# MoE stage: scatter of expert outputs delayed by a second tile, and a reordered start of the expert weight loads

A Trainium2 kernel in raw Bass, reviewed for correctness before it was run.

## The reference

~~~python
import math
import jax, jax.numpy as jnp
from jax import lax
import numpy as np
D_MODEL = 1024
BATCH = 1
SEQ = 1024
DEPTH = 2
N_MIXERS = 2
N_ATTN_LAYERS = (DEPTH + 1) // 2
N_POOL_LAYERS = DEPTH // 2
EPS = 1e-6
HEAD_DIM = 64
N_HEADS = D_MODEL // (2 * HEAD_DIM)
ATTN_WIDTH = N_HEADS * 2 * HEAD_DIM
Q_BLOCK = 128
NUM_BUCKETS = 32
MAX_EXACT = NUM_BUCKETS // 2
MAX_DISTANCE = 128
POOL_WINDOWS = (2, 4, 8, 16)
N_POOL_GROUPS = len(POOL_WINDOWS)
GROUP_WIDTH = D_MODEL // N_POOL_GROUPS
N_EXPERT_GROUPS = 4
EXPERTS_PER_GROUP = 8
N_EXPERTS = N_EXPERT_GROUPS * EXPERTS_PER_GROUP
TOP_K = 2
EXPERT_FF = D_MODEL // 2
EXPERT_BLOCK = 128
kernel_name = "hybrid_diffattn_pool_hmoe"
def rms_norm(x, gain):
    xf = x.astype(jnp.float32)
    y = xf * lax.rsqrt(jnp.mean(xf * xf, axis=-1, keepdims=True) + EPS)
    return (y * gain.astype(jnp.float32)).astype(x.dtype)
def rel_bucket(dist):
    n = jnp.maximum(dist, 0)
    nf = jnp.maximum(n, 1).astype(jnp.float32)
    large = MAX_EXACT + (jnp.log(nf / MAX_EXACT) / math.log(MAX_DISTANCE / MAX_EXACT)
                         * (NUM_BUCKETS - MAX_EXACT)).astype(jnp.int32)
    large = jnp.minimum(large, NUM_BUCKETS - 1)
    return jnp.where(n < MAX_EXACT, n, large)
def diff_attention(h, w_qkv, q_gain, k_gain, lq1, lk1, lq2, lk2, subln_gain, w_o, rel_bias, lambda_init):
    B, S, _ = h.shape
    qkv = h @ w_qkv
    q, k, v = jnp.split(qkv, 3, axis=-1)
    q = rms_norm(q.reshape(B, S, N_HEADS, 2, HEAD_DIM), q_gain) * (HEAD_DIM ** -0.5)
    k = rms_norm(k.reshape(B, S, N_HEADS, 2, HEAD_DIM), k_gain)
    v = v.reshape(B, S, N_HEADS, 2 * HEAD_DIM)
    lam = (jnp.exp(jnp.sum(lq1.astype(jnp.float32) * lk1.astype(jnp.float32)))
           - jnp.exp(jnp.sum(lq2.astype(jnp.float32) * lk2.astype(jnp.float32))) + lambda_init)
    n_blk = S // Q_BLOCK
    qb = q.reshape(B, n_blk, Q_BLOCK, N_HEADS, 2, HEAD_DIM).transpose(1, 0, 2, 3, 4, 5)
    k_pos = jnp.arange(S)
    def one_block(args):
        qi, bi = args
        q_pos = bi * Q_BLOCK + jnp.arange(Q_BLOCK)
        dist = q_pos[:, None] - k_pos[None, :]
        bias = rel_bias.astype(jnp.float32)[rel_bucket(dist)].transpose(2, 0, 1)
        logits = jnp.einsum('bqhcd,bkhcd->bhcqk', qi, k).astype(jnp.float32) + bias[None, :, None]
        logits = jnp.where((dist >= 0)[None, None, None], logits, -jnp.inf)
        p = jax.nn.softmax(logits, axis=-1)
        a = p[:, :, 0] - lam * p[:, :, 1]
        return jnp.einsum('bhqk,bkhe->bqhe', a.astype(v.dtype), v)
    o = lax.map(one_block, (qb, jnp.arange(n_blk)))
    o = o.transpose(1, 0, 2, 3, 4).reshape(B, S, N_HEADS, 2 * HEAD_DIM)
    o = rms_norm(o, subln_gain) * (1.0 - lambda_init)
    return o.reshape(B, S, ATTN_WIDTH) @ w_o
def multiscale_pool(h, w_in, w_group, w_out, scale):
    B, S, _ = h.shape
    u = (h @ w_in).reshape(B, S, N_POOL_GROUPS, GROUP_WIDTH)
    uf = u.astype(jnp.float32)
    csum = jnp.cumsum(uf, axis=1)
    pos1 = jnp.arange(1, S + 1)
    outs = []
    for g, w in enumerate(POOL_WINDOWS):
        c = csum[:, :, g]
        shifted = jnp.pad(c, ((0, 0), (w, 0), (0, 0)))[:, :S]
        cnt = jnp.minimum(pos1, w).astype(jnp.float32)[None, :, None]
        outs.append((c - shifted) / cnt - uf[:, :, g])
    pooled = jnp.stack(outs, axis=2).astype(h.dtype)
    mixed = jnp.einsum('bsgc,gce->bsge', pooled, w_group).reshape(B, S, D_MODEL)
    return (mixed @ w_out) * scale
def routed_experts(xf, expert, weight, w_gate, w_up, w_down):
    T, D = xf.shape
    A = T * TOP_K
    e_flat = expert.reshape(A)
    tok = jnp.arange(A, dtype=jnp.int32) // TOP_K
    wt = weight.reshape(A)
    order = jnp.argsort(e_flat)
    e_sorted = e_flat[order]
    counts = jnp.bincount(e_flat, length=N_EXPERTS)
    padded = (counts + EXPERT_BLOCK - 1) // EXPERT_BLOCK * EXPERT_BLOCK
    pad_end = jnp.cumsum(padded)
    pad_start = pad_end - padded
    start = jnp.cumsum(counts) - counts
    dest = pad_start[e_sorted] + jnp.arange(A) - start[e_sorted]
    n_blocks = -(-A // EXPERT_BLOCK) + N_EXPERTS
    P = n_blocks * EXPERT_BLOCK
    slot_tok = jnp.full((P,), T, jnp.int32).at[dest].set(tok[order])
    slot_w = jnp.zeros((P,), jnp.float32).at[dest].set(wt[order])
    block_expert = jnp.minimum(
        jnp.searchsorted(pad_end, jnp.arange(n_blocks) * EXPERT_BLOCK, side='right'), N_EXPERTS - 1)
    x_pad = jnp.concatenate([xf, jnp.zeros((1, D), xf.dtype)], axis=0)
    xb = x_pad[slot_tok].reshape(n_blocks, EXPERT_BLOCK, D)
    def expert_block(args):
        xe, e = args
        return (jax.nn.silu(xe @ w_gate[e]) * (xe @ w_up[e])) @ w_down[e]
    yb = lax.map(expert_block, (xb, block_expert)).reshape(P, D)
    out = jnp.zeros((T + 1, D), jnp.float32).at[slot_tok].add(yb.astype(jnp.float32) * slot_w[:, None])
    return out[:T].astype(xf.dtype)
def hier_moe(h, wg1, bg1, wg2, bg2, w_gate, w_up, w_down):
    B, S, D = h.shape
    T = B * S
    xf = h.reshape(T, D)
    g_prob = jax.nn.softmax((xf @ wg1).astype(jnp.float32) + bg1.astype(jnp.float32), axis=-1)
    gp, gidx = lax.top_k(g_prob, 1)
    e_logit = ((xf @ wg2).astype(jnp.float32) + bg2.astype(jnp.float32)).reshape(T, N_EXPERT_GROUPS, EXPERTS_PER_GROUP)
    e_sel = jnp.take_along_axis(e_logit, gidx[:, :, None], axis=1)[:, 0]
    ev, eidx = lax.top_k(e_sel, TOP_K)
    weight = jax.nn.softmax(ev, axis=-1) * gp
    expert = gidx * EXPERTS_PER_GROUP + eidx
    return routed_experts(xf, expert, weight, w_gate, w_up, w_down).reshape(B, S, D)
def setup_inputs(seed: int = 0) -> dict:
    key = jax.random.key(seed)
    ks = jax.random.split(key, 32)
    f32 = jnp.float32
    nrm = lambda k, shp, s: jax.random.normal(k, shp, f32) * s
    nA, nP, L = N_ATTN_LAYERS, N_POOL_LAYERS, DEPTH
    return {
        "x": nrm(ks[0], (BATCH, SEQ, D_MODEL), 1.0),
        "rel_bias": nrm(ks[1], (NUM_BUCKETS, N_HEADS), 0.5),
        "attn_norm": 1.0 + nrm(ks[2], (nA, D_MODEL), 0.05),
        "w_qkv": nrm(ks[3], (nA, D_MODEL, 3 * ATTN_WIDTH), D_MODEL ** -0.5),
        "q_gain": 1.0 + nrm(ks[4], (nA, HEAD_DIM), 0.05),
        "k_gain": 1.0 + nrm(ks[5], (nA, HEAD_DIM), 0.05),
        "lambda_q1": nrm(ks[6], (nA, HEAD_DIM), 0.1),
        "lambda_k1": nrm(ks[7], (nA, HEAD_DIM), 0.1),
        "lambda_q2": nrm(ks[8], (nA, HEAD_DIM), 0.1),
        "lambda_k2": nrm(ks[9], (nA, HEAD_DIM), 0.1),
        "subln_gain": 1.0 + nrm(ks[10], (nA, 2 * HEAD_DIM), 0.05),
        "w_o": nrm(ks[11], (nA, ATTN_WIDTH, D_MODEL), ATTN_WIDTH ** -0.5),
        "pool_norm": 1.0 + nrm(ks[12], (nP, D_MODEL), 0.05),
        "pool_w_in": nrm(ks[13], (nP, D_MODEL, D_MODEL), D_MODEL ** -0.5),
        "pool_w_group": nrm(ks[14], (nP, N_POOL_GROUPS, GROUP_WIDTH, GROUP_WIDTH), GROUP_WIDTH ** -0.5),
        "pool_w_out": nrm(ks[15], (nP, D_MODEL, D_MODEL), D_MODEL ** -0.5),
        "pool_scale": 1.0 + nrm(ks[16], (nP, D_MODEL), 0.1),
        "ffn_norm": 1.0 + nrm(ks[17], (L, D_MODEL), 0.05),
        "router_group_w": nrm(ks[18], (L, D_MODEL, N_EXPERT_GROUPS), D_MODEL ** -0.5),
        "router_group_b": nrm(ks[19], (L, N_EXPERT_GROUPS), 0.01),
        "router_expert_w": nrm(ks[20], (L, D_MODEL, N_EXPERTS), D_MODEL ** -0.5),
        "router_expert_b": nrm(ks[21], (L, N_EXPERTS), 0.01),
        "w_gate": nrm(ks[22], (L, N_EXPERTS, D_MODEL, EXPERT_FF), D_MODEL ** -0.5),
        "w_up": nrm(ks[23], (L, N_EXPERTS, D_MODEL, EXPERT_FF), D_MODEL ** -0.5),
        "w_down": nrm(ks[24], (L, N_EXPERTS, EXPERT_FF, D_MODEL), EXPERT_FF ** -0.5),
    }
def reference(x, rel_bias, attn_norm, w_qkv, q_gain, k_gain, lambda_q1, lambda_k1, lambda_q2, lambda_k2,
              subln_gain, w_o, pool_norm, pool_w_in, pool_w_group, pool_w_out, pool_scale,
              ffn_norm, router_group_w, router_group_b, router_expert_w, router_expert_b,
              w_gate, w_up, w_down):
    for i in range(DEPTH):
        j = i // N_MIXERS
        if i % N_MIXERS == 0:
            lambda_init = 0.8 - 0.6 * math.exp(-0.3 * i)
            h = rms_norm(x, attn_norm[j])
            x = x + diff_attention(h, w_qkv[j], q_gain[j], k_gain[j], lambda_q1[j], lambda_k1[j],
                                   lambda_q2[j], lambda_k2[j], subln_gain[j], w_o[j], rel_bias, lambda_init)
        else:
            h = rms_norm(x, pool_norm[j])
            x = x + multiscale_pool(h, pool_w_in[j], pool_w_group[j], pool_w_out[j], pool_scale[j])
        h = rms_norm(x, ffn_norm[i])
        x = x + hier_moe(h, router_group_w[i], router_group_b[i], router_expert_w[i], router_expert_b[i],
                         w_gate[i], w_up[i], w_down[i])
    return x
_drawn_inputs = setup_inputs
def setup_inputs(seed=0):
    import zlib
    import numpy as np
    out = dict(_drawn_inputs(seed))
    spreads = {}
    factors = {'lambda_k2': 3.072, 'router_group_b': 3.118, 'router_expert_b': 3.358}
    for name, (base, spread) in spreads.items():
        noise = np.random.default_rng([zlib.crc32(name.encode()), seed]).standard_normal(out[name].shape)
        drawn = base * np.exp(spread * noise) if base else spread * noise
        out[name] = __import__('jax').numpy.asarray(drawn.astype(out[name].dtype))
    for name, factor in factors.items():
        out[name] = (out[name] * factor).astype(out[name].dtype)
    return out
~~~

## The kernel before

This version passed the check below.

Parts that the change does not touch are left out, as marked.

~~~python
import math
from contextlib import ExitStack
import numpy as np
import concourse.bass as bass
from concourse import mybir
D = 1024
S = 1024
P = 128
NT = S // P
KD = D // P
HEADS = 8
HD = 64
WINDOWS = (2, 4, 8, 16)
PAD = max(WINDOWS)
GROUPS, PER_GROUP = 4, 8
NE = GROUPS * PER_GROUP
FF = D // 2
KF = FF // P
BANK = 512
EPS = 1e-6
LAMBDA_INIT = 0.8 - 0.6 * math.exp(-0.3 * 0)
BIG = 3.0e38
MASKED = -1.0e30
IDX0 = 64.0
NO_SLOT = 1 << 20
BUCKETS = 32
RING = 3
LINE = 3 * P - 1
# ... lines 29 to 35 left out
C_END = C_FLIP + P
# ... lines 37 to 60 left out
def hybrid_trunk_kernel(nc, t, out):
    f32, i32 = mybir.dt.float32, mybir.dt.int32
    ALU, ACT, AX = mybir.AluOpType, mybir.ActivationFunctionType, mybir.AxisListType
    ds = bass.ds
    ctx = ExitStack()
    with ctx:
        def sb(name, shape, dt=f32):
            return ctx.enter_context(nc.sbuf_tensor(name, shape, dt))
        def sem(name):
            return ctx.enter_context(nc.semaphore(name))
        def dram(name, shape, dt=f32):
            return nc.dram_tensor(name, shape, dt, kind="Internal")
        def row_of(ap, n, offset=0):
            return bass.AP(tensor=ap.tensor, offset=offset, ap=[[0, P], [1, n]])
        line_dram = dram("bias_line", (HEADS, LINE + 1))
# ... lines 76 to 133 left out
        b_router = view(E0 + 2496, GROUPS + NE)
        slot_all = view(E0 + 4096, NT, NE, dt=i32)
        gather_all = view(E0 + 4352, NT, NE, dt=i32)
        no_slots = view(E0 + 4608, 256, dt=i32)
        w_in = view(R2, KD, D)
        w_out = view(R2 + 8192, KD, D)
        UW = PAD + S
# ... lines 141 to 145 left out
        mixedT = view(R1, KD, S)
        const = sb("const", [P, C_END])
        ident, tri = const[:, C_IDENT:C_IDENT + P], const[:, C_TRI:C_TRI + P]
        assignment = sb("assignment", [P, 2 * NT], i32)
        gains = sb("gains", [P, 4, KD])
        qk_gain = sb("qk_gain", [P, 4])
        sub_gain = sb("sub_gain", [P, 1])
        small = sb("small", [P, 88])
        eps_t = small[:, 0:1]
        neg_lam = small[:, 1:2]
# ... lines 156 to 159 left out
        rsum = small[:, 40:44].rearrange("p (a b) -> p a b", a=2)
        coef = small[:, 44:46]
        x_ssq, x_std, x_rstd = small[:, 64:72], small[:, 72:80], small[:, 80:88]
        ones = sb("ones", [P, P])
        t8 = sb("t8", [P, 12, NT])
        gate_w = sb("gate_w", [P, NT, 2])
        dest = sb("dest", [P, NT, 2], i32)
        counts = sb("counts", [P, 4, NE])
        meta = sb("meta", [1, NE, 4], i32)
        total = sb("total", [1, 1], i32)
        gather_now = sb("gather_now", [P, 1], i32)
        scatter_now = sb("scatter_now", [P, 1], i32)
        scatter_next = sb("scatter_next", [P, 1], i32)
        psum = ctx.enter_context(nc.psum_tensor("psum", [P, 8 * BANK], f32))
        def bank(b, n=1):
            return psum[:, BANK * b:BANK * (b + n)]
        phase_done = sem("phase_done")
        x_in = [sem(f"x_in{j}") for j in range(4)]
        params_in, rel_in = sem("params_in"), sem("rel_in")
        rel_zeroed, line_psum, line_sb, line_stored, strip_in = (
            sem(n) for n in ("rel_zeroed", "line_psum", "line_sb", "line_stored", "strip_in"))
        strip_turned, strip_kept = sem("strip_turned"), sem("strip_kept")
        lam_sums, lam_exp = sem("lam_sums"), sem("lam_exp")
        dve_link, act_link = sem("dve_link"), sem("act_link")
        norm_ssq, norm_std = sem("norm_ssq"), sem("norm_std")
# ... lines 185 to 187 left out
        NORMS = ["attn", "ffn0", "pool", "ffn1"]
        PAIRS = NT // 2
# ... lines 190 to 202 left out
        mixer_mm, mixer_scaled, mixer_added = sem("mixer_mm"), sem("mixer_scaled"), sem("mixer_added")
        router_in, table_cleared, clear_ready, act_in, act_out, masks, ranks, dests, tabled, table_in, lists = (
            sem(n) for n in ("router_in", "table_cleared", "clear_ready", "act_in", "act_out", "masks", "ranks",
                             "dests", "tabled", "table_in", "lists"))
        stored = [sem(f"stored{b}") for b in range(2)]
        logits = [sem(f"logits{b}") for b in range(2)]
        biased = [sem(f"biased{b}") for b in range(2)]
        w_in_sem = [[sem(f"w{k}_in{b}") for b in range(RING)] for k in range(3)]
        pair_in = [sem(f"pair_in{b}") for b in range(2)]
        pair_used = [sem(f"pair_used{b}") for b in range(2)]
        sum_link = sem("sum_link")
        class Moe:
            def __init__(self, l):
                def s(n):
                    return sem(f"moe{l}_{n}")
                self.pool_link = s("pool_link")
                self.rows_in, self.turned, self.xT_kept = s("rows_in"), s("turned"), s("xT_kept")
                self.gate_up, self.silu, self.hidden = s("gate_up"), s("silu"), s("hidden")
                self.down, self.y_kept, self.scattered = s("down"), s("y_kept"), s("scattered")
        moe_of = [Moe(0), Moe(1)]
        w_in_in, pool_in, u_mm, u_kept, pooled, pool_link, mix_mm, mix_kept, pads = (
            sem(n) for n in ("w_in_in", "pool_in", "u_mm", "u_kept", "pooled", "pool_link", "mix_mm", "mix_kept",
                             "pads"))
        out_stored = sem("out_stored")
        N_PARAMS = 20
        CREDITS = [(s, 1) for s in (qk_ssq, qk_ready)]
        for m in moe_of:
            CREDITS += [(m.y_kept, 1), (m.turned, 1)]
        PH = ["attn_norm", "qkv", "attention", "projection", "moe0", "pool", "moe1"]
        def end_phase(eng, name):
            eng.drain().then_inc(phase_done, 1)
            eng.wait_ge(phase_done, 4 * (PH.index(name) + 1))
        def after_phase(eng, name):
            eng.wait_ge(phase_done, 4 * (PH.index(name) + 1))
        class Link:
            def __init__(self, eng, s, base=0):
                self.eng, self.s, self.base, self.n = eng, s, base, 0
            def __call__(self, ins):
                ins.then_inc(self.s, 1)
                self.n += 1
# ... lines 243 to 245 left out
        def _(sp):
# ... lines 247 to 253 left out
            n_params = [0]
            def param(dst, src):
                sp.dma_start(dst, src, allow_slow_non_contiguous=True).then_inc(params_in, 16)
                n_params[0] += 1
            param(const[:], t["const"])
            param(assignment[:], t["assignment"])
            for j, src in enumerate((t["attn_norm"][0], t["pool_norm"][0], t["ffn_norm"][0], t["ffn_norm"][1])):
                param(gains[:, j, :], src.rearrange("(k p) -> p k", p=P))
            for c in range(2):
                for n in range(4):
# ... lines 264 to 276 left out
            sp.wait_ge(line_sb, 1)
            sp.dma_start(line_dram.ap(), line[0:HEADS]).then_inc(line_stored, 16)
            for n in range(2, 6):
                sp.wait_ge(qkv_mm, NT * (n - 1))
                load_wqkv(n)
            after_phase(sp, "qkv")
            sp.wait_ge(line_stored, 16)
            sp.dma_start(strip_flipped, bass.AP(tensor=line_dram, offset=0, ap=[[1, P], [LINE + 1, HEADS], [1, 2 * P]])
                         ).then_inc(strip_in, 16)
            sp.wait_ge(strip_turned, 1)
# ... lines 287 to 299 left out
                    sp.dma_start(rows[:, i, :], normed[i % 2]).then_inc(stored[i % 2], 16)
            def moe(l, before):
                m, once = moe_of[l], l + 1
                after_phase(sp, before)
                def load_weights(e, b, k):
                    src = (t["w_gate"], t["w_up"], t["w_down"])[k][l]
                    src = src[ds(e, 1)].rearrange("a (k p) n -> p (a k) n", p=P) if not isinstance(e, int) else \
                        src[e].rearrange("(k p) n -> p k n", p=P)
                    sp.dma_start(wslot[b][k], src).then_inc(w_in_sem[k][b], 16)
                sp.wait_ge(clear_ready, once)
                sp.dma_start(slots_dram[l].ap().rearrange("(p a) b -> p (a b)", p=P), no_slots
                             ).then_inc(table_cleared, 16)
                for k in range(3):
                    load_weights(0, 0, k)
                sp.wait_ge(tabled, 16 * 2 * NT * once)
                sp.dma_start(slot_all, slots_dram[l].ap().rearrange("(j p e) b -> p j (e b)", p=P, e=NE)
                             ).then_inc(table_in, 16)
                sp.wait_ge(lists, once)
                first = [NE // RING * l + (l if j < NE % RING else 0) for j in range(RING)]
                sp.wait_ge(m.rows_in, 16)
                for e in (1, 2):
                    for k in range(3):
                        if (e, k) >= (1, 2):
                            e2, k2 = divmod(3 * e + k - 2, 3)
                            sp.wait_ge(w_in_sem[k2][e2], 16 * (first[e2] + 1))
                        load_weights(e, e, k)
                def next_expert(e, b, turn_of_slot):
                    before, prev = (b - 1) % RING, turn_of_slot - (b == 0)
                    in_flight = [(before, 1, prev), (before, 2, prev), (b, 0, turn_of_slot)]
                    tiles_through = sp.value_load(meta[0:1, ds(e - 2, 1), 1:2], min_val=1, max_val=64)
                    products_through = sp.to_reg(tiles_through * KF)
                    landed = [sp.to_reg(16 * (first[slot] + turn_ + 1)) for slot, _, turn_ in in_flight]
                    for k in range(3):
                        slot, kind, _ = in_flight[k]
                        sp.wait_ge(w_in_sem[kind][slot], landed[k])
                        if k == 0:
                            sp.wait_ge(m.gate_up, products_through)
                        if k == 2:
                            sp.wait_ge(m.down, tiles_through)
                        load_weights(e, b, k)
                with sp.Fori(1, NE // RING) as er:
                    for b in range(RING):
                        next_expert(er * RING + b, b, er)
                for b in range(NE % RING):
                    next_expert(NE // RING * RING + b, b, NE // RING)
            def pairs_in(l, prefetch):
                m = moe_of[l]
                tiles = sp.value_load(total[0:1, 0:1], min_val=1, max_val=64)
                sp.wait_ge(m.scattered, tiles * 16 + 32)
                pairs = expert_out_dram[l].rearrange("(t p k) d -> p t k d", p=P, k=2)
                for i in range(NT):
                    b = i % 2
                    if i >= 2:
                        sp.wait_ge(pair_used[b], PAIRS * l + i // 2)
                    sp.dma_start(y_pair[b], pairs[:, i]).then_inc(pair_in[b], 16)
                    if i == 4 and prefetch:
                        prefetch()
                    if l == 1 and i >= 1:
                        store_out(i - 1)
                if l == 1:
                    store_out(NT - 1)
# ... lines 361 to 375 left out
            after_phase(sp, "moe1")
            pairs_in(1, None)
            sp.wait_ge(out_stored, 16 * NT)
        def norm_act(act, name, i, scratch):
# ... lines 380 to 384 left out
            nc.scalar.activation(x_std[:, i:i + 1], x_ssq[:, i:i + 1], ACT.Sqrt, bias=eps_t, scale=1.0 / D
                                 ).then_inc(norm_std, 1)
        def norm_rows(dve, link, name, i, dst):
            n0, b = NORMS.index(name), i % 2
            dve.wait_ge(norm_std, NT * n0 + i + 1)
# ... lines 390 to 394 left out
            nc.vector.tensor_scalar(dst[b], x[:, i, :], x_rstd[:, i:i + 1], None, ALU.mult
                                    ).then_inc(norm_rows_ready[b], 1)
        def norm_turn(pe, name, i, src, bank_of):
            n0, b = PAIRS * NORMS.index(name), i % 2
            pe.wait_ge(norm_rows_ready[b], n0 + i // 2 + 1)
# ... lines 400 to 403 left out
            turn(lambda k: src[b][:, P * k:P * (k + 1)], bank_of(b), KD, norm_turned[b])
        def norm_keep(dve, name, i, bank_of, dst, gain):
            b = i % 2
            dve.wait_ge(norm_turned[b], PAIRS * NORMS.index(name) + i // 2 + 1)
# ... lines 408 to 414 left out
        def pool_banks(b):
            return 4 + 2 * b
        def turn(src, dst_bank, n, done):
            for k in range(n):
                last = nc.tensor.transpose(psum[:, BANK * dst_bank + P * k:BANK * dst_bank + P * (k + 1)],
# ... lines 420 to 422 left out
        def _(pe):
# ... lines 424 to 499 left out
            def att_turn(qb, st, par, turned_before):
# ... lines 501 to 503 left out
                turn(lambda k: prob0[par][:, P * k:P * (k + 1)], turn_bank, qb + 1, p_turned)
            def att_pe(hp, first):
                for k in range(16):
                    s, qb = divmod(k, 8)
# ... lines 508 to 523 left out
            LOGIT_BANK = 2
            def mixer_out(l, src, weights, ready):
                n0 = PAIRS * NORMS.index(f"ffn{l}")
                for i in range(NT + 2):
# ... lines 528 to 562 left out
            def moe(l):
                m, once = moe_of[l], l + 1
                pe.wait_ge(masks, once)
                nc.tensor.matmul(psum[:, 3072:3072 + 256], tri, t256[3].rearrange("p a b -> p (a b)"),
                                 start=True, stop=True)
                nc.tensor.matmul(psum[:, 3584:3584 + 256], ones[:], t256[3].rearrange("p a b -> p (a b)"),
                                 start=True, stop=True).then_inc(ranks, 1)
                GATE, UP, TURN, DOWN = 0, 2, 4, 6
                def turn_rows(g1):
                    pe.wait_ge(m.rows_in, 16 * g1)
                    turn(lambda k: x_rows[:, P * k:P * (k + 1)], TURN, KD, m.turned)
                pe.wait_ge(lists, once)
                turn_rows(1)
                def expert(e, b, turn_of_slot):
                    wg, wu, wd = wslot[b]
                    loaded = NE // RING * l + (l if b < NE % RING else 0) + turn_of_slot + 1
                    tiles = pe.value_load(meta[0:1, ds(e, 1), 0:1], min_val=1, max_val=8)
                    before = pe.value_load(meta[0:1, ds(e, 1), 1:2], min_val=0, max_val=64)
                    with pe.Fori(0, tiles) as j:
                        g = before + j
                        for k in range(2):
                            pe.wait_ge(w_in_sem[k][b], 16 * loaded)
                        pe.wait_ge(m.xT_kept, g + 1)
                        for f in range(KF):
                            if f >= 2:
                                pe.wait_ge(m.hidden, KF * g + f - 1)
                            for w, at in ((wg, GATE + f % 2), (wu, UP + f % 2)):
                                for k in range(KD):
                                    last = nc.tensor.matmul(psum[:, BANK * at:BANK * at + P],
                                                            w[:, k, P * f:P * (f + 1)], xT[:, k, :],
                                                            start=k == 0, stop=k == KD - 1)
                            last.then_inc(m.gate_up, 1)
                        turn_rows(g + 2)
                        pe.wait_ge(w_in_sem[2][b], 16 * loaded)
                        pe.wait_ge(m.hidden, KF * g + KF)
                        pe.wait_ge(m.y_kept, 2 * g + 1)
                        for half in range(2):
                            for f in range(KF):
                                last = nc.tensor.matmul(bank(DOWN + half), hiddenT[:, f, :],
                                                        wd[:, f, BANK * half:BANK * (half + 1)],
                                                        start=f == 0, stop=f == KF - 1)
                        last.then_inc(m.down, 1)
                with pe.Fori(0, NE // RING) as er:
                    for b in range(RING):
                        expert(er * RING + b, b, er)
                for b in range(NE % RING):
                    expert(NE // RING * RING + b, b, NE // RING)
                end_phase(pe, f"moe{l}")
            moe(0)
            n0 = PAIRS * NORMS.index("pool")
            def u_product(n):
                half, c = divmod(n, KD)
                if c == 0:
                    for b in range(2):
# ... lines 617 to 646 left out
            mixer_out(1, lambda i, k: mixedT[:, k, P * i:P * (i + 1)], w_out,
                      lambda i: pe.wait_ge(mix_kept, 16) if i == 0 else None)
            end_phase(pe, "pool")
            moe(1)
        @block.scalar
        def _(act):
# ... lines 653 to 673 left out
            end_phase(act, "qkv")
            def att_exp(hp, k, c, first):
                st, par, width = 16 * hp + k, k % 2, P * (k % 8 + 1)
                act.wait_ge(maxed[c], st + 1)
# ... lines 678 to 681 left out
                nc.scalar.activation((prob0[par] if c == 0 else prob1)[:, 0:width],
                                     psum[:, BANK * 2 * c:BANK * 2 * c + width], ACT.Exp,
                                     bias=neg_max[:, par, c:c + 1], accum_out=sums[:, par, c:c + 1]
                                     ).then_inc(exped[c], 1)
            def att_keep(st, qb, first):
                act.wait_ge(p_turned, st + 1)
                if not first:
                    act.wait_ge(av_done, st)
                nc.scalar.activation(probT[:, 0:qb + 1, :].rearrange("p a b -> p (a b)"),
                                     psum[:, BANK * 4:BANK * 4 + P * (qb + 1)], ACT.Copy).then_inc(p_kept, 1)
            def att_act(hp, first):
                for k in range(16):
                    for c in range(2):
                        att_exp(hp, k, c, first)
                    if not (first and k < 1):
                        att_keep(16 * hp + k - 1, (k - 1) % 8, first and k < 2)
            att_act(0, True)
            with act.Fori(1, 4) as hp:
                att_act(hp, False)
            att_keep(63, 7, False)
            end_phase(act, "attention")
            for i in range(-2, NT):
# ... lines 704 to 714 left out
            def moe(l):
                m, once = moe_of[l], l + 1
                act.wait_ge(act_in, 2 * l + 1)
                nc.scalar.activation(t32[1].rearrange("p a b -> p (a b)"), t32[0].rearrange("p a b -> p (a b)"),
                                     ACT.Exp).then_inc(act_out, 1)
                act.wait_ge(act_in, 2 * l + 2)
                nc.scalar.activation(t8[:, 7, :], t8[:, 6, :], ACT.Exp).then_inc(act_out, 1)
                act.wait_ge(lists, once)
                tiles = act.value_load(total[0:1, 0:1], min_val=1, max_val=64)
                with act.Fori(0, tiles) as g:
                    for f in range(KF):
                        act.wait_ge(m.gate_up, KF * g + f + 1)
                        nc.scalar.activation(gated[:, f, :], bank(f % 2)[:, 0:P], ACT.Silu).then_inc(m.silu, 1)
                    act.wait_ge(m.down, g + 1)
                    act.wait_ge(m.scattered, 16 * g + 32)
                    nc.scalar.activation(y_rows[:, 0:BANK], bank(6), ACT.Copy).then_inc(m.y_kept, 1)
                end_phase(act, f"moe{l}")
            moe(0)
            for i in range(NT):
                act.wait_ge(pair_used[i % 2], i // 2 + 1)
                norm_act(act, "pool", i, square)
            act.wait_ge(pads, 1)
            for n in range(2 * KD):
                half, c = divmod(n, KD)
                act.wait_ge(u_mm, n + 1)
                nc.scalar.activation(uT[:, c, PAD + BANK * half:PAD + BANK * (half + 1)], bank(n % 4), ACT.Copy
                                     ).then_inc(u_kept, 1)
            for n in range(16):
                c, half = divmod(n, 2)
                act.wait_ge(mix_mm, n + 1)
                nc.scalar.activation(mixedT[:, c, BANK * half:BANK * (half + 1)], bank(4 + n % 2), ACT.Copy
# ... lines 746 to 752 left out
        def _(dve):
# ... lines 754 to 778 left out
            with dve.Fori(0, 2) as np_:
                chunk_link = Link(dve, qk_link, np_ * 16)
                for k in range(16):
                    u = 16 * np_ + k
                    dve.wait_ge(qk_sq, u + 1)
                    nc.vector.tensor_reduce(out=ssq, in_=qk_square, axis=AX.X, op=ALU.add).then_inc(qk_ssq, 1)
                    dve.wait_ge(qk_std, u + 1)
                    chunk_link(nc.vector.reciprocal(rstd, std))
# ... lines 787 to 791 left out
                    nc.vector.tensor_scalar(qkT[:, ds(n * 4, 4), P * (k % 8):P * (k % 8 + 1)],
                                            bank(4 + k % 2).rearrange("p (a b) -> p a b", a=4),
                                            qk_gain[:, ds(n, 1)], None, ALU.mult).then_inc(qk_kept, 1)
            end_phase(dve, "qkv")
            dve.wait_ge(strip_turned, 1)
# ... lines 797 to 820 left out
            def att_out(h, st, par, qb):
# ... lines 822 to 824 left out
                nc.vector.tensor_scalar(dst, psum[:, BANK * (6 + par):BANK * (6 + par) + P], rsum[:, par, 0:1], None,
                                        ALU.mult).then_inc(o_kept, 1)
            def att_dve(hp, first, al):
                for k in range(16):
                    att_prep(hp, k, 0, al)
# ... lines 830 to 848 left out
            def o_norm(i):
                dve.wait_ge(o_sq, i + 1)
                nc.vector.tensor_reduce(out=ssq, in_=o_square, axis=AX.X, op=ALU.add).then_inc(o_ssq, 1)
                dve.wait_ge(o_std, i + 1)
                link(nc.vector.reciprocal(rstd, std))
# ... lines 854 to 858 left out
            def keep_o(i):
# ... lines 860 to 862 left out
                nc.vector.tensor_scalar(oT[i % 2].rearrange("p a b -> p (a b)"), bank(4, 2), sub_gain[:, 0:1],
                                        None, ALU.mult).then_inc(oT_kept, 1)
            def mixer_out(l):
                name = f"ffn{l}"
# ... lines 867 to 906 left out
            def moe(l):
                m, once = moe_of[l], l + 1
                gain = gains[:, 2 + l, :]
                nc.vector.memset(no_slots, NO_SLOT).then_inc(clear_ready, 1)
                for b in range(2):
                    dve.wait_ge(biased[b], PAIRS * once)
                r = link
                iota4 = const[:, C_IOTA4:C_IOTA4 + GROUPS].unsqueeze(1).to_broadcast([P, NT, GROUPS])
# ... lines 915 to 955 left out
                r(nc.vector.tensor_tensor(out=gate_w[:, :, 1], in0=gate_w[:, :, 0], in1=ed, op=ALU.mult))
                dve.wait_ge(ranks, once)
                before, in_tile, pos = t256[4], t256[5], t256[6]
                r(nc.vector.tensor_copy(in_tile, psum[:, 3584:3584 + 256].rearrange("p (a b) -> p a b", a=NT)))
# ... lines 960 to 974 left out
                r(nc.vector.tensor_tensor(out=full, in0=cnt[0:1].unsqueeze(2).to_broadcast([1, NE, 7]),
                                          in1=const[0:1, C_THR:C_THR + 7].unsqueeze(1).to_broadcast([1, NE, 7]),
                                          op=ALU.is_gt))
                r(nc.vector.tensor_reduce(out=ntile[0:1], in_=full, axis=AX.X, op=ALU.add))
                r(nc.vector.tensor_scalar(ntile[0:1], ntile[0:1], 1.0, None, ALU.add))
                r(nc.vector.tensor_tensor_scan(out=upto[0:1], data0=ones[0:1, 0:NE], data1=ntile[0:1], initial=0.0,
                                               op0=ALU.mult, op1=ALU.add))
# ... lines 982 to 986 left out
                nc.vector.memset(view(E0, 2, D), 0.0)
                dve.wait_ge(table_in, 16 * once)
                nc.vector.tensor_scalar(gather_all, slot_all, 1, None, ALU.arith_shift_right).then_inc(lists, 1)
                dve.wait_ge(lists, once)
                tiles = dve.value_load(total[0:1, 0:1], min_val=1, max_val=64)
                def keep_rows(g1):
                    dve.wait_ge(m.turned, g1 + 1)
                    nc.vector.tensor_tensor(out=xT, in0=bank(4, 2).rearrange("p (k q) -> p k q", k=KD),
                                            in1=gain.unsqueeze(2).to_broadcast([P, KD, P]), op=ALU.mult
                                            ).then_inc(m.xT_kept, 1)
                keep_rows(1)
                with dve.Fori(0, tiles) as g:
                    for f in range(KF):
                        dve.wait_ge(m.silu, KF * g + f + 1)
                        nc.vector.tensor_tensor(out=hiddenT[:, f, :], in0=gated[:, f, :],
                                                in1=bank(2 + f % 2)[:, 0:P], op=ALU.mult
                                                ).then_inc(m.hidden, 1)
                    keep_rows(g + 2)
                    dve.wait_ge(m.down, g + 1)
                    dve.wait_ge(m.scattered, 16 * g + 32)
                    nc.vector.tensor_copy(y_rows[:, BANK:], bank(7)).then_inc(m.y_kept, 1)
                end_phase(dve, f"moe{l}")
            def combine(l, i):
                b = i % 2
                dve.wait_ge(pair_in[b], 16 * (PAIRS * l + i // 2 + 1))
                nc.vector.scalar_tensor_tensor(out=x[:, i, :], in0=y_pair[b][:, 0, :], scalar=gate_w[:, i, 0:1],
                                               in1=x[:, i, :], op0=ALU.mult, op1=ALU.add).then_inc(sum_link, 1)
                dve.wait_ge(sum_link, NT * l + i + 1)
                nc.vector.scalar_tensor_tensor(out=x[:, i, :], in0=y_pair[b][:, 1, :], scalar=gate_w[:, i, 1:2],
                                               in1=x[:, i, :], op0=ALU.mult, op1=ALU.add
                                               ).then_inc(pair_used[b], 1)
            moe(0)
# ... lines 1019 to 1027 left out
            nc.vector.memset(uT[:, :, 0:PAD], 0.0).then_inc(pads, 1)
            pl = Link(dve, pool_link)
            for c in range(KD):
                w = WINDOWS[c // 2]
# ... lines 1032 to 1052 left out
        def _(pool):
            last_token = pool.to_reg(S - 1)
            last_assignment = pool.to_reg(2 * S - 1)
            for s, n in CREDITS:
                pool.sem_inc(s, n)
            end_phase(pool, "attn_norm")
            end_phase(pool, "qkv")
            def stage_pair(hp, first):
                for s in range(2):
                    h = 2 * hp + s
                    if not first:
                        pool.wait_ge(scores[1], NT * (h - 1))
                    for dst, head in ((q_head[s], h), (k_head[s], h + HEADS)):
                        nc.gpsimd.tensor_copy(dst, qkT[:, ds(head, 1), :].rearrange("p a b -> p (a b)")
                                              ).then_inc(staged[s], 1)
            stage_pair(0, True)
            with pool.Fori(1, HEADS // 2) as hp:
                stage_pair(hp, False)
            end_phase(pool, "attention")
            end_phase(pool, "projection")
            def moe(l):
                m, once = moe_of[l], l + 1
                pool.wait_ge(dests, once)
                pool.wait_ge(table_cleared, 16 * once)
                for i in range(NT):
                    for k in range(2):
                        nc.gpsimd.indirect_dma_start(
                            out=slots_dram[l].ap(),
                            out_offset=bass.IndirectOffsetOnAxis(ap=dest[:, i, k:k + 1], axis=0),
                            in_=assignment[:, 2 * i + k:2 * i + k + 1], in_offset=None).then_inc(tabled, 16)
                pool.wait_ge(lists, once)
                for b in range(2):
                    pool.wait_ge(stored[b], 16 * PAIRS * once)
                def gather(filled):
                    filled = pool.to_reg(filled)
                    pool.wait_ge(lists, once)
                    pool.wait_ge(m.pool_link, filled)
                    nc.gpsimd.indirect_dma_start(
                        out=x_rows, out_offset=None, in_=normed_dram[l],
                        in_offset=bass.IndirectOffsetOnAxis(ap=gather_now[:, 0:1], axis=0),
                        bounds_check=last_token, oob_is_err=False).then_inc(m.rows_in, 16)
                def scatter(g):
                    landed, filled, kept = pool.to_reg(16 * g + 16), pool.to_reg(3 * g + 4), pool.to_reg(2 * g + 1)
                    pool.wait_ge(lists, once)
                    pool.wait_ge(m.scattered, landed)
                    nc.gpsimd.tensor_copy(scatter_now[:], scatter_next[:]).then_inc(m.pool_link, 1)
                    pool.wait_ge(lists, once)
                    pool.wait_ge(m.pool_link, filled)
                    pool.wait_ge(m.y_kept, kept)
                    nc.gpsimd.indirect_dma_start(
                        out=expert_out_dram[l],
                        out_offset=bass.IndirectOffsetOnAxis(ap=scatter_now[:, 0:1], axis=0), in_=y_rows,
                        in_offset=None, bounds_check=last_assignment, oob_is_err=False).then_inc(m.scattered, 16)
                nc.gpsimd.tensor_copy(scatter_now[:], no_slots[:, 0:1]).then_inc(m.pool_link, 1)
                nc.gpsimd.tensor_copy(scatter_next[:], no_slots[:, 0:1]).then_inc(m.pool_link, 1)
                pool.wait_ge(m.pool_link, 2)
                nc.gpsimd.indirect_dma_start(
                    out=expert_out_dram[l], out_offset=bass.IndirectOffsetOnAxis(ap=scatter_now[:, 0:1], axis=0),
                    in_=y_rows, in_offset=None, bounds_check=last_assignment, oob_is_err=False
                    ).then_inc(m.scattered, 16)
                with pool.Fori(0, NE) as e:
                    tiles = pool.value_load(meta[0:1, ds(e, 1), 0:1], min_val=1, max_val=8)
                    before = pool.value_load(meta[0:1, ds(e, 1), 1:2], min_val=0, max_val=64)
                    with pool.Fori(0, tiles) as j:
                        g = before + j
                        pool.wait_ge(m.turned, g + 1)
                        nc.gpsimd.tensor_copy(gather_now[:], gather_all[:, ds(j, 1), ds(e, 1)].rearrange(
                            "p a b -> p (a b)")).then_inc(m.pool_link, 1)
                        gather(3 * g + 3)
                        scatter(g)
                        nc.gpsimd.tensor_copy(scatter_next[:], slot_all[:, ds(j, 1), ds(e, 1)].rearrange(
                            "p a b -> p (a b)")).then_inc(m.pool_link, 1)
                last = pool.value_load(total[0:1, 0:1], min_val=1, max_val=64)
                pool.wait_ge(m.turned, last + 1)
                gather(3 * last + 2)
                landed, filled, kept = (pool.to_reg(v) for v in (16 * last + 16, 3 * last + 3, 2 * last + 1))
                pool.wait_ge(lists, once)
                pool.wait_ge(m.scattered, landed)
                nc.gpsimd.tensor_copy(scatter_now[:], scatter_next[:]).then_inc(m.pool_link, 1)
                pool.wait_ge(lists, once)
                pool.wait_ge(m.pool_link, filled)
                pool.wait_ge(m.y_kept, kept)
                nc.gpsimd.indirect_dma_start(
                    out=expert_out_dram[l], out_offset=bass.IndirectOffsetOnAxis(ap=scatter_now[:, 0:1], axis=0),
                    in_=y_rows, in_offset=None, bounds_check=last_assignment, oob_is_err=False
                    ).then_inc(m.scattered, 16)
                end_phase(pool, f"moe{l}")
            moe(0)
            end_phase(pool, "pool")
            moe(1)
_INS = ["x", "rel_bias", "attn_norm", "w_qkv", "q_gain", "k_gain", "lambda_q1", "lambda_k1", "lambda_q2",
        "lambda_k2", "subln_gain", "w_o", "pool_norm", "pool_w_in", "pool_w_group", "pool_w_out", "pool_scale",
        "ffn_norm", "router_group_w", "router_group_b", "router_expert_w", "router_expert_b", "w_gate", "w_up",
        "w_down"]
def kernel(**inputs):
    import numpy as _np
    import concourse.bacc as _bacc
    from concourse import mybir as _mybir
    from concourse.bass_utils import run_bass_kernel_spmd as _run
    nc = _bacc.Bacc("TRN2", target_bir_lowering=False, num_devices=1)
    arrays, aps = {}, {}
    given = {name: _np.ascontiguousarray(inputs[name]) for name in _INS}
# ... lines 1155 to 1157 left out
    for name, a in given.items():
        arrays[f"in_{name}"] = a
        aps[name] = nc.dram_tensor(f"in_{name}", a.shape, _mybir.dt.from_np(a.dtype), kind="ExternalInput").ap()
    out = nc.dram_tensor("out", (1, S, D), _mybir.dt.float32, kind="ExternalOutput").ap()
# ... lines 1162 to 1165 left out
~~~

## The change

The scatter of expert outputs now trails the gather by two tiles instead of one, so the Pool queue no longer stops for the newest tile before it gathers the next. Two `scatter_next` index lists form a small shift register in front of `scatter_now`, and the credits and waits on `y_kept`, `scattered` and `pool_link` move to match. On the SP queue, the weights of expert 1 are issued during routing, while the DMA engines are otherwise idle. Expert 2's weights still follow the first gather.

~~~diff
--- before.py
+++ after.py
@@ -168,9 +168,9 @@
         meta = sb("meta", [1, NE, 4], i32)
         total = sb("total", [1, 1], i32)
         gather_now = sb("gather_now", [P, 1], i32)
         scatter_now = sb("scatter_now", [P, 1], i32)
-        scatter_next = sb("scatter_next", [P, 1], i32)
+        scatter_next = [sb(f"scatter_next{j}", [P, 1], i32) for j in range(2)]
         psum = ctx.enter_context(nc.psum_tensor("psum", [P, 8 * BANK], f32))
         def bank(b, n=1):
             return psum[:, BANK * b:BANK * (b + n)]
         phase_done = sem("phase_done")
@@ -226,9 +226,9 @@
         out_stored = sem("out_stored")
         N_PARAMS = 20
         CREDITS = [(s, 1) for s in (qk_ssq, qk_ready)]
         for m in moe_of:
-            CREDITS += [(m.y_kept, 1), (m.turned, 1)]
+            CREDITS += [(m.y_kept, 3), (m.turned, 1)]
         PH = ["attn_norm", "qkv", "attention", "projection", "moe0", "pool", "moe1"]
         def end_phase(eng, name):
             eng.drain().then_inc(phase_done, 1)
             eng.wait_ge(phase_done, 4 * (PH.index(name) + 1))
@@ -308,22 +308,21 @@
                     sp.dma_start(wslot[b][k], src).then_inc(w_in_sem[k][b], 16)
                 sp.wait_ge(clear_ready, once)
                 sp.dma_start(slots_dram[l].ap().rearrange("(p a) b -> p (a b)", p=P), no_slots
                              ).then_inc(table_cleared, 16)
-                for k in range(3):
-                    load_weights(0, 0, k)
+                for e, k in ((0, 0), (0, 1), (0, 2), (1, 0), (1, 1)):
+                    load_weights(e, e, k)
                 sp.wait_ge(tabled, 16 * 2 * NT * once)
                 sp.dma_start(slot_all, slots_dram[l].ap().rearrange("(j p e) b -> p j (e b)", p=P, e=NE)
                              ).then_inc(table_in, 16)
+                load_weights(1, 1, 2)
                 sp.wait_ge(lists, once)
                 first = [NE // RING * l + (l if j < NE % RING else 0) for j in range(RING)]
                 sp.wait_ge(m.rows_in, 16)
-                for e in (1, 2):
-                    for k in range(3):
-                        if (e, k) >= (1, 2):
-                            e2, k2 = divmod(3 * e + k - 2, 3)
-                            sp.wait_ge(w_in_sem[k2][e2], 16 * (first[e2] + 1))
-                        load_weights(e, e, k)
+                load_weights(2, 2, 0)
+                load_weights(2, 2, 1)
+                sp.wait_ge(w_in_sem[0][2], 16 * (first[2] + 1))
+                load_weights(2, 2, 2)
                 def next_expert(e, b, turn_of_slot):
                     before, prev = (b - 1) % RING, turn_of_slot - (b == 0)
                     in_flight = [(before, 1, prev), (before, 2, prev), (b, 0, turn_of_slot)]
                     tiles_through = sp.value_load(meta[0:1, ds(e - 2, 1), 1:2], min_val=1, max_val=64)
@@ -344,9 +343,9 @@
                     next_expert(NE // RING * RING + b, b, NE // RING)
             def pairs_in(l, prefetch):
                 m = moe_of[l]
                 tiles = sp.value_load(total[0:1, 0:1], min_val=1, max_val=64)
-                sp.wait_ge(m.scattered, tiles * 16 + 32)
+                sp.wait_ge(m.scattered, tiles * 16 + 48)
                 pairs = expert_out_dram[l].rearrange("(t p k) d -> p t k d", p=P, k=2)
                 for i in range(NT):
                     b = i % 2
                     if i >= 2:
@@ -594,9 +593,9 @@
                             last.then_inc(m.gate_up, 1)
                         turn_rows(g + 2)
                         pe.wait_ge(w_in_sem[2][b], 16 * loaded)
                         pe.wait_ge(m.hidden, KF * g + KF)
-                        pe.wait_ge(m.y_kept, 2 * g + 1)
+                        pe.wait_ge(m.y_kept, 2 * g + 3)
                         for half in range(2):
                             for f in range(KF):
                                 last = nc.tensor.matmul(bank(DOWN + half), hiddenT[:, f, :],
                                                         wd[:, f, BANK * half:BANK * (half + 1)],
@@ -725,9 +724,9 @@
                     for f in range(KF):
                         act.wait_ge(m.gate_up, KF * g + f + 1)
                         nc.scalar.activation(gated[:, f, :], bank(f % 2)[:, 0:P], ACT.Silu).then_inc(m.silu, 1)
                     act.wait_ge(m.down, g + 1)
-                    act.wait_ge(m.scattered, 16 * g + 32)
+                    act.wait_ge(m.scattered, 16 * g + 48)
                     nc.scalar.activation(y_rows[:, 0:BANK], bank(6), ACT.Copy).then_inc(m.y_kept, 1)
                 end_phase(act, f"moe{l}")
             moe(0)
             for i in range(NT):
@@ -1002,9 +1001,9 @@
                                                 in1=bank(2 + f % 2)[:, 0:P], op=ALU.mult
                                                 ).then_inc(m.hidden, 1)
                     keep_rows(g + 2)
                     dve.wait_ge(m.down, g + 1)
-                    dve.wait_ge(m.scattered, 16 * g + 32)
+                    dve.wait_ge(m.scattered, 16 * g + 48)
                     nc.vector.tensor_copy(y_rows[:, BANK:], bank(7)).then_inc(m.y_kept, 1)
                 end_phase(dve, f"moe{l}")
             def combine(l, i):
                 b = i % 2
@@ -1090,53 +1089,46 @@
                     nc.gpsimd.indirect_dma_start(
                         out=x_rows, out_offset=None, in_=normed_dram[l],
                         in_offset=bass.IndirectOffsetOnAxis(ap=gather_now[:, 0:1], axis=0),
                         bounds_check=last_token, oob_is_err=False).then_inc(m.rows_in, 16)
-                def scatter(g):
-                    landed, filled, kept = pool.to_reg(16 * g + 16), pool.to_reg(3 * g + 4), pool.to_reg(2 * g + 1)
-                    pool.wait_ge(lists, once)
-                    pool.wait_ge(m.scattered, landed)
-                    nc.gpsimd.tensor_copy(scatter_now[:], scatter_next[:]).then_inc(m.pool_link, 1)
+                def scatter(filled, kept):
+                    filled, kept = pool.to_reg(filled), pool.to_reg(kept)
                     pool.wait_ge(lists, once)
                     pool.wait_ge(m.pool_link, filled)
                     pool.wait_ge(m.y_kept, kept)
                     nc.gpsimd.indirect_dma_start(
                         out=expert_out_dram[l],
                         out_offset=bass.IndirectOffsetOnAxis(ap=scatter_now[:, 0:1], axis=0), in_=y_rows,
                         in_offset=None, bounds_check=last_assignment, oob_is_err=False).then_inc(m.scattered, 16)
-                nc.gpsimd.tensor_copy(scatter_now[:], no_slots[:, 0:1]).then_inc(m.pool_link, 1)
-                nc.gpsimd.tensor_copy(scatter_next[:], no_slots[:, 0:1]).then_inc(m.pool_link, 1)
-                pool.wait_ge(m.pool_link, 2)
-                nc.gpsimd.indirect_dma_start(
-                    out=expert_out_dram[l], out_offset=bass.IndirectOffsetOnAxis(ap=scatter_now[:, 0:1], axis=0),
-                    in_=y_rows, in_offset=None, bounds_check=last_assignment, oob_is_err=False
-                    ).then_inc(m.scattered, 16)
+                def next_list(dst, src, sem_, count):
+                    count = pool.to_reg(count)
+                    pool.wait_ge(lists, once)
+                    pool.wait_ge(sem_, count)
+                    nc.gpsimd.tensor_copy(dst[:], src).then_inc(m.pool_link, 1)
+                for empty in (scatter_now, *scatter_next):
+                    nc.gpsimd.tensor_copy(empty[:], no_slots[:, 0:1]).then_inc(m.pool_link, 1)
+                scatter(3, 1)
                 with pool.Fori(0, NE) as e:
                     tiles = pool.value_load(meta[0:1, ds(e, 1), 0:1], min_val=1, max_val=8)
                     before = pool.value_load(meta[0:1, ds(e, 1), 1:2], min_val=0, max_val=64)
                     with pool.Fori(0, tiles) as j:
                         g = before + j
                         pool.wait_ge(m.turned, g + 1)
                         nc.gpsimd.tensor_copy(gather_now[:], gather_all[:, ds(j, 1), ds(e, 1)].rearrange(
                             "p a b -> p (a b)")).then_inc(m.pool_link, 1)
-                        gather(3 * g + 3)
-                        scatter(g)
-                        nc.gpsimd.tensor_copy(scatter_next[:], slot_all[:, ds(j, 1), ds(e, 1)].rearrange(
-                            "p a b -> p (a b)")).then_inc(m.pool_link, 1)
+                        gather(4 * g + 4)
+                        next_list(scatter_now, scatter_next[0][:], m.scattered, 16 * g + 16)
+                        scatter(4 * g + 5, 2 * g + 1)
+                        nc.gpsimd.tensor_copy(scatter_next[0][:], scatter_next[1][:]).then_inc(m.pool_link, 1)
+                        next_list(scatter_next[1], slot_all[:, ds(j, 1), ds(e, 1)].rearrange("p a b -> p (a b)"),
+                                  m.pool_link, 4 * g + 6)
                 last = pool.value_load(total[0:1, 0:1], min_val=1, max_val=64)
                 pool.wait_ge(m.turned, last + 1)
-                gather(3 * last + 2)
-                landed, filled, kept = (pool.to_reg(v) for v in (16 * last + 16, 3 * last + 3, 2 * last + 1))
-                pool.wait_ge(lists, once)
-                pool.wait_ge(m.scattered, landed)
-                nc.gpsimd.tensor_copy(scatter_now[:], scatter_next[:]).then_inc(m.pool_link, 1)
-                pool.wait_ge(lists, once)
-                pool.wait_ge(m.pool_link, filled)
-                pool.wait_ge(m.y_kept, kept)
-                nc.gpsimd.indirect_dma_start(
-                    out=expert_out_dram[l], out_offset=bass.IndirectOffsetOnAxis(ap=scatter_now[:, 0:1], axis=0),
-                    in_=y_rows, in_offset=None, bounds_check=last_assignment, oob_is_err=False
-                    ).then_inc(m.scattered, 16)
+                gather(4 * last + 3)
+                next_list(scatter_now, scatter_next[0][:], m.scattered, 16 * last + 16)
+                scatter(4 * last + 4, 2 * last + 1)
+                next_list(scatter_now, scatter_next[1][:], m.scattered, 16 * last + 32)
+                scatter(4 * last + 5, 2 * last + 3)
                 end_phase(pool, f"moe{l}")
             moe(0)
             end_phase(pool, "pool")
             moe(1)
~~~

## The check

The check is the build for the chip, then a run in the instruction-level simulator with its race detector on. The run must end, and the outputs must be finite and agree with the reference within bounds. The ways it can end:

A. it passes
B. a data race: two accesses to the same memory (SBUF, PSUM or DRAM) that nothing orders, a PSUM bank conflict among them
C. a semaphore race: a wait that different increments can meet, or an increment or clear that is not ordered with a wait and can change what the wait sees
D. deadlock or hang: instructions wait on each other for ever, whether the build finds the cycle, the simulator stops, or the run times out
E. NaN or inf turns up in an output or on the way
F. wrong values: finite, but they differ from the reference by more than the check allows
G. a read of memory that was never written or still holds another tile's data, or an access out of bounds
H. the build refuses the kernel: no space, an operand or instruction that the hardware rules do not allow, or a check of the builder such as low-precision accumulation
I. the chip stops the program with an error

## The review, before the run

**`y_rows` (one buffer, lag two).** ACT and DVE write it and the scatter DMA reads it. The empty scatter brings `scattered` to 16, and iteration g brings it to 16g+32. Iteration g sends tile g-2. Overwriting `y_rows` with tile g needs tile g-1 sent, which happens in iteration g+1 at 16g+48. Both writers wait for exactly that: `wait_ge(m.scattered, 16 * g + 48)`.

**`y_kept`.** The credit is 3 and each tile adds 2.
- Pool waits 2g+1 in iteration g, which means tiles 0..g-2 are kept.
- Tile g-1 cannot be kept before iteration g's scatter lands, so no later increment can meet that wait.
- The waits of 1 (empty scatter and g=0) and 3 (g=1) are met by the credit alone.
- PE waits `2 * g + 3`, so tile g-1 is out of banks 6 and 7 before tile g's down product. That is correct.

**`pool_link`.** Three initial copies give 3, and each iteration adds four. The values are 4g+4 after `gather_now`, 4g+5 after `scatter_now`, 4g+6 after the shift and 4g+7 after the new list. The waits `4 * g + 4`, `4 * g + 5` and `4 * g + 6` match. The tail starts at 4·last+3, then reaches +4 and +5, as written.

**Index lists.**
- `scatter_now` is rewritten only after `scattered` reaches 16g+16, when the previous scatter has finished reading it.
- The copy from `scatter_next[0]` waits on `scattered`, not on `pool_link`. The preceding `gather(4 * g + 4)` already waited for every earlier Pool copy, so the Pool hazard is closed.
- The shift overwrites `scatter_next[0]` after the wait for 4g+5, when its reader is done.
- `scatter_next[1]` is overwritten after 4g+6, when the shift has read it.
- After the loop the lists hold tiles last-2 and last-1, and the tail sends both.

**Totals.** One empty scatter, `last` in the loop and two in the tail give 16·last+48, the value in `pairs_in`. The final ACT/DVE write needs 16·last+32, which the first tail scatter supplies. Only one scatter is ever in flight on this semaphore.

**Deadlock.** Iteration g+1 gathers before it scatters, and that scatter needs only tile g-1. PE's `turn_rows(g + 2)` needs gather g+1, which stands behind scatter g, which needs tile g-2. Every wait points backwards. Each expert has at least one tile because of the added 1.0, so short totals do not arise.

**Empty scatters.** There are now three. They read `y_rows` before any tile is written; the DVE memset of `view(E0, 2, D)` ahead of `lists` appears to cover it, and the old version already relied on the same bytes. `NO_SLOT` exceeds the bound, so nothing is written.

**Weight semaphores.** Each `w_in_sem[k][b]` still has one load in flight. Reloads are gated by `gate_up` and `down`, behind PE's own waits. `first[2]` is 10·l, so the kept wait of 16·(10·l+1) names the right load. The dropped waits only paced bandwidth.

**Least trust: the early loads into `wslot[1]`.** These used to follow `lists` and `rows_in`. The latter also implied that the `normed` stores had landed, because Pool waits on `stored[b]` before it gathers. Now loads (1,0) and (1,1) follow only the phase barrier and `clear_ready`. If routing scratch lay inside slot 1, this would be a race. The views are not shown. `b_router`, `slot_all`, `gather_all` and `no_slots` are at E0 offsets, which suggests that the routing scratch is there and outside the weight slots. Slot 0 was already loaded this early. Slot 2, where leftovers might lie, still waits for `rows_in`. The doubt remains, but nothing shown points to an overlap.

**Space and registers.** One more [P,1] tensor and a few more `to_reg` calls are small. Numerics are unchanged.

A 78%, B 13%, C 3%, D 2%, E 0.5%, F 1%, G 1%, H 1%, I 0.5%

Forecast: A.

## The result

The version passed the check.

## Which parts matter

Each of these was run through the same check:

- the change without its part at lines 320 to 348 (from `for e in (1, 2):`) of the kernel before: failed with a data race ("RaceCondition: Single-core race (core 0) / WRITE(arena) without proper synchronization with prior op WRITE(arena) that updates w2_in1 to 16, but this WRITE only waited on w2_in1 >= 0. Both are SDMA packets (numbered per (queue, engine) ring, over the whole run, in the order their producers registered them): prior is packets on HWDGE queue of SP (qSPDynamicHW) engines 0,1,2,3,4,5,6,7,8,9,10,11,12,13,14,15 (#53 on engine 0); current is packets on HWDGE queue of SP (qSPDynamicHW) engines 0,1,2,3,4,5,6,7,8,9,10,11,12,13,14,15 (#56 on engine 0): same ring (en")

## Why

**What the runs decide.** The full change passed. One reduced version was run: the added early loads stayed, but the part from `for e in (1, 2):` down to the wait in `pairs_in` was put back as before. It failed with a data race on `arena`, on semaphore `w2_in1`.

**The weight loads.** The new code issues each of expert 1's three loads once. `(1, 0)` and `(1, 1)` go out beside expert 0's, and `load_weights(1, 1, 2)` follows the `slot_all` read. Expert 2's three loads come after `rows_in`. So each `w_in_sem[k][b]` has one load in flight.

In the reduced version the old loop issues expert 1's loads a second time. At `(1, 2)` it computes `divmod(3, 3)`, so it waits on `w_in_sem[0][1]`, a different semaphore. The second write of the down weights then has no wait on the first, which matches "only waited on w2_in1 >= 0". The repeated `(1, 0)` and `(1, 1)` have no wait of their own either; the message does not say why `w2_in1` was named.

The dropped waits for `(1, 2)`, `(2, 0)` and `(2, 1)` guarded no second write to one slot. Later reloads of slots 0 and 1 follow `m.gate_up` and `m.down`, which PE raises after its own waits on the loads.

**`y_rows`.** The empty scatter brings `scattered` to 16 and iteration g brings it to 16g+32, sending tile g-2. Tile g-1 has left the buffer at 16g+48, the value in both writers' `wait_ge(m.scattered, 16 * g + 48)`. With the old +32, tile 1 could be written at 48, while tile 0 leaves only at 64 (not run).

**`y_kept`.** With a credit of 3, Pool's wait for 2g+1 means tiles 0 to g-2 are kept by both ACT and DVE. Neither can raise it for tile g-1 before `scattered` reaches 16g+32, which iteration g's own scatter supplies, so an early increment from one engine cannot stand in for the other.

PE's `2 * g + 3` frees banks 6 and 7 of tile g-1. Neither ACT nor DVE can run ahead past that wait, since tile g's increment needs `m.down` at g+1.

With the credit left at 1, Pool's scatter in iteration 1 would need `y_kept` 3, hence tile 0 kept. Tile 0 needs `scattered` 48, which that scatter raises: a hang (not run).

**Index lists.** Three initial copies and four per iteration give 4g+3 on entry; the waits 4g+4, 4g+5 and 4g+6 follow one by one. `next_list(scatter_now, scatter_next[0][:], m.scattered, 16 * g + 16)` waits on no `pool_link` count, just for the DMA and for `lists`, which is already met. The shift that wrote `scatter_next[0]` is ordered by the earlier `gather(4 * g + 4)`. In the tail `gather(4 * last + 3)` does the same for both lists. Without the 4g+6 wait, no semaphore would order the new list's write of `scatter_next[1]` after the shift's read of it (not run).

**The end.** One empty scatter, `last` in the loop and two in the tail make 16·last+48, the value in `pairs_in`. The reduced version also put +32 back there, but the failure reported was the weight race, so that run says nothing about this line.

**Not settled.** No run isolates the credit, the scatter waits, the list shift or the `pairs_in` value; those rest on the counts above and on the pass. The addresses of `wslot` and `normed` are left out above, so that early loads into slot 1 meet no live data rests on the pass alone.

## On a chip

The pass covers the tile counts routed from one set of inputs under the simulator's order of events; other routings and the chip's real timing were not run. The Trainium skill, "GPSIMD Engine Reference", says program order does not hold the Pool cores to one another, and here each gather and scatter, whose descriptors a pair of those cores generates from an index list that all eight wrote, has its own `pool_link` wait. The list shifts copy within each core's own partitions, which is not the case that page warns of. Whether the earlier weight loads and the longer lag save time is shown by nothing here.

## The review in hindsight

The forecast was right. The deciding step was working the lag through in numbers: "Overwriting `y_rows` with tile g needs tile g-1 sent, which happens in iteration g+1 at 16g+48", then matching credit 3, the waits 2g+1 and 2g+3, and the total 16·last+48. It also saw that the `scatter_next[0]` copy is covered by the gather's wait and not by its own.

One step was thin. "Each `w_in_sem[k][b]` still has one load in flight" was stated without listing the calls. The reduced run failed on exactly this property, when the old loop loaded expert 1 again on top of the early loads. Listing (0,0) to (2,2) once each, from the new lines, would have closed it for the prologue.

The least-trusted place, early loads into `wslot[1]`, was well chosen, but the doubt there was address overlap. The run with a part put back shows another way for the same lines to fail: a load issued twice.

## What to carry to other kernels

When loads are moved earlier, list every issue per slot and semaphore over the whole prologue and check that none is left behind in its old place. A second load into a slot must be ordered after the first has landed, for instance by a wait on the first load's own semaphore or on one raised after such a wait, and after the slot's readers are done; in the run with the old loop put back, the repeated down load waited on another load's semaphore, and the run raced. The Trainium skill, "DMA: Bandwidth & Descriptors", adds that two DMAs in flight on one semaphore can satisfy a wait before the first has fully landed.
